# A change to a kernel

A Trainium2 kernel in raw Bass. Each change is traced through the code before it is run; then its result is given, and at the end why.

## The inputs

From the reference program:

~~~python
D_MODEL = 1024
BATCH = 1
SEQ = 256
DEPTH = 1
MEM_LEN = 256
NORM_EPS = 1e-6
SSD_HEAD_DIM = 64
SSD_HEADS = D_MODEL // SSD_HEAD_DIM
SSD_INNER = SSD_HEADS * SSD_HEAD_DIM
SSD_GROUPS = 4
SSD_HEADS_PER_GROUP = SSD_HEADS // SSD_GROUPS
SSD_STATE = 128
SSD_CONV = 4
SSD_CHUNK = 128
SSD_CONV_CH = SSD_INNER + 2 * SSD_GROUPS * SSD_STATE
FOX_HEAD_DIM = 128
FOX_HEADS = D_MODEL // FOX_HEAD_DIM
FOX_INNER = FOX_HEADS * FOX_HEAD_DIM
Q_BLOCK = 128
N_BRANCH = 2
IN_SPLITS = (SSD_INNER, SSD_CONV_CH, SSD_HEADS, FOX_INNER, FOX_INNER, FOX_INNER, FOX_HEADS, N_BRANCH * D_MODEL)
IN_COLS = sum(IN_SPLITS)
X_HEADS = 4
X_HEAD_DIM = D_MODEL // X_HEADS
N_EXPERTS = 32
TOP_K = 4
D_EXPERT = D_MODEL
SWIGLU_ALPHA = 1.702
SWIGLU_LIMIT = 7.0
EXPERT_BLOCK = 128
kernel_name = 'hybrid_ssd_fox_moe_layer'
~~~

The reference program's inputs, by name, type and shape:

~~~text
x: float32 [1, 256, 1024]
mem: float32 [1, 256, 1024]
norm_mix_g: float32 [1, 1024]
w_in: float32 [1, 1024, 8216]
conv_w: float32 [1, 4, 2048]
conv_b: float32 [1, 2048]
dt_bias: float32 [1, 16]
a_log: float32 [1, 16]
d_skip: float32 [1, 16]
ssd_norm_g: float32 [1, 1024]
w_ssd_branch: float32 [1, 1024, 1024]
b_forget: float32 [1, 8]
w_fox_branch: float32 [1, 1024, 1024]
b_gates: float32 [1, 2, 1024]
w_out: float32 [1, 1024, 1024]
norm_cross_g: float32 [1, 1024]
norm_mem_g: float32 [1, 1024]
w_cross_q: float32 [1, 1024, 1024]
w_cross_kv: float32 [1, 1024, 2048]
w_cross_o: float32 [1, 1024, 1024]
norm_ffn_g: float32 [1, 1024]
w_router: float32 [1, 1024, 32]
b_router: float32 [1, 32]
w_expert_in: float32 [1, 32, 1024, 2048]
b_expert_in: float32 [1, 32, 2048]
w_expert_out: float32 [1, 32, 1024, 1024]
b_expert_out: float32 [1, 32, 1024]
norm_final_g: float32 [1024]
~~~

## The kernel

This version passes the check below. Parts that the changes do not touch are left out, as marked.

~~~python
from contextlib import ExitStack
import numpy as np
import concourse.bass as bass
from concourse import mybir
D = 1024
S = 256
P = 128
KT = D // P
TB = S // P
SSD_H, SSD_P = 16, 64
SSD_G = 4
FOX_H = 8
X_H, X_D = 4, 256
NE, TOPK = 32, 4
DE = 1024
SLOTS = 64
MAX_EXTRA = S // SLOTS - 1
MAX_ITEMS = NE + TOPK * S // SLOTS
NI = 64
CHUNKS = 6
# ... lines 21 to 23 left out
NO_SLOT = 4096.0
# ... lines 25 to 28 left out
def layer_program(nc, x, mem, norm_mix_g, w_in, conv_w, conv_b, dt_bias, a_log, d_skip, ssd_norm_g,
# ... lines 30 to 36 left out
    def add(name, w, col0, *numbers):
# ... lines 38 to 58 left out
        return next(u for u, (a, b, _) in enumerate(units) if (a, b) == (name, n))
# ... lines 60 to 68 left out
    with ExitStack() as ctx:
        def sb(name, shape, dt=f32):
            return ctx.enter_context(nc.sbuf_tensor(name, shape, dt))
        def sem(name):
            return ctx.enter_context(nc.semaphore(name))
# ... lines 74 to 111 left out
        hT = tiles(page(22), KT)
# ... lines 113 to 126 left out
        wdf = late[:, 768:960].rearrange("p (k n) -> p k n", k=KT)
# ... lines 128 to 140 left out
        pe1x = sb("pe1x", [P, NI])
        ident = sb("ident", [P, P])
        ident_r = sb("ident_r", [24, 24], f32r)
        tri = sb("tri", [P, 384])
        c_d = sb("c_d", [P, 1])
        c_s = sb("c_s", [P, P])
# ... lines 147 to 149 left out
        wrt = sb("wrt", [P, KT, NE])
        actok = sb("actok", [P, TB, 24])
        st = sb("st", [P, TB])
        gst = sb("gst", [P, TB, SSD_G])
        mx = sb("mx", [P, 2, 2])
        warm = st[:, 0:1]
        rsum = sb("rsum", [P, 2, 2])
        rinv = sb("rinv", [P, 2, 2])
        iota = sb("iota", [P, 2, NI])
        iotai = sb("iotai", [P, 2, NI], i32)
        islot = sb("islot", [P, 2, NI])
        ifurther = sb("ifurther", [NE, 2, NI])
        fulls = sb("fulls", [NE, MAX_EXTRA])
        rowi = sb("rowi", [P, 1], i32)
        rowf = sb("rowf", [P, 1])
        tab = sb("tab", [P, 25 * 64])
        table_at = iter(range(0, 25 * 64, 64))
        def table(n, rows=P):
            at = [next(table_at) for _ in range(n)][0]
# ... lines 169 to 184 stand in the diff
        ec = sb("ec", [NE, 8])
        meta = sb("meta", [1, NI + 1], i32)
        ps = ctx.enter_context(nc.psum_tensor("ps", [P, 8, 512], f32))
        CW, CB, G_MIX, G_CROSS, G_MEM, G_FFN, G_SSD, B_GATE = 0, 64, 80, 88, 96, 104, 112, 120
# ... lines 189 to 217 left out
                                                     sem("yf_hi"), sem("yf_lo"))
        gate_sig = sem("gate_sig")
        x_psum, x_max, x_exp, x_norm = sem("x_psum"), sem("x_max"), sem("x_exp"), sem("x_norm")
# ... lines 221 to 228 stand in the diff
            sem("cnt_psum"), sem("extra_ready"), sem("off_psum"), sem("posm_ready"),
            sem("ptr_psum"), sem("ptr_ready"))
        table_ready, item_psum, item_ready, meta_ready = (
            sem("table_ready"), sem("item_psum"), sem("item_ready"), sem("meta_ready"))
        ld_b1, ld_b2 = sem("ld_b1"), sem("ld_b2")
# ... lines 234 to 237 left out
        sel_ready, sg_ready, selb_ready = sem("sel_ready"), sem("sg_ready"), sem("selb_ready")
# ... lines 239 to 256 left out
        def _(sp_):
            for half in range(2):
                cols = slice(512 * half, 512 * (half + 1))
                sp_.dma_start(xin[:, :, cols], x[0][:, cols].rearrange("(b p) d -> p b d", p=P)).then_inc(ld_xs[half], 16)
            def load(u):
                if u >= 2:
                    sp_.wait_ge(w_lo_ready, 2 * (u - 1))
                sp_.dma_start(raw_w[u % 2], units[u][2].rearrange("(k p) n -> p k n", p=P)).then_inc(w_loaded[u % 2], 16)
            def piece(n, h):
                cols = slice(PAGE * h, PAGE * (h + 1))
                sp_.dma_start(e_slot(n)[:, cols], e_chunk(n // CHUNKS, n % CHUNKS)[:, cols]).then_inc(e_loaded[n], 16)
            load(0)
            load(1)
            sp_.dma_start(memin, mem[0].rearrange("(b p) d -> p b d", p=P)).then_inc(ld_mem, 16)
            sp_.dma_start(wdf[:, :, 0:16], win[:, C_DT:C_DT + 16].rearrange("(k p) n -> p k n", p=P)).then_inc(ld_small, 16)
            sp_.dma_start(wdf[:, :, 16:24], win[:, C_F:C_F + 8].rearrange("(k p) n -> p k n", p=P)).then_inc(ld_small, 16)
            sp_.dma_start(bdf[:, 0:16], dt_bias[0].partition_broadcast(P)).then_inc(ld_small, 16)
            sp_.dma_start(bdf[:, 16:24], b_forget[0].partition_broadcast(P)).then_inc(ld_small, 16)
            sp_.dma_start(alog[:, :], a_log[0].partition_broadcast(P)).then_inc(ld_small, 16)
            sp_.dma_start(brt[:, :], b_router[0].partition_broadcast(P)).then_inc(ld_small, 16)
            sp_.dma_start(dall[:, :], d_skip[0].partition_broadcast(P)).then_inc(ld_skip, 16)
            sp_.dma_start(wrt[:, :, :], w_router[0].rearrange("(k p) n -> p k n", p=P)).then_inc(ld_small, 16)
            for u in range(2, unit("out", 3)):
                load(u)
                if u < 6:
                    rows = slice(32 * (u - 2), 32 * (u - 1))
                    sp_.dma_start(b1raw[rows, :, :], b_ein[0].rearrange("e (b h j) -> e b h j", b=2, h=2)[:, :, (u - 2) // 2, :]).then_inc(ld_b1, 16)
            sp_.wait_ge(a_lo_ready, SPLIT["merged"] + 4)
            ahead = [(0, 0), (0, 1), (1, 0), (1, 1), (2, 0), (2, 1), (6, 0), (6, 1)]
            for u in range(unit("out", 3), unit("cv", 1)):
                load(u)
                if ahead:
                    if ahead[0] == (6, 0):
                        sp_.wait_ge(a_lo_ready, SPLIT["u2"] + 4)
                    piece(*ahead.pop(0))
            load(unit("cv", 1))
            sp_.wait_ge(w_done, 2 * unit("cq", 3) + 2)
# ... lines 294 to 298 left out
            sp_.wait_ge(xo_psum, X_H)
# ... lines 300 to 305 left out
            sp_.wait_ge(w_lo_ready, 2 * NU)
            for h in range(2):
                piece(8, h)
            sp_.wait_ge(w_done, 2 * NU)
            for n in (5, 9):
                for h in range(2):
                    piece(n, h)
# ... lines 313 to 327 stand in the diff
                    e = sp_.value_load(meta[0:1, bass.ds(i, 1)], min_val=0, max_val=NE - 1)
                    for s in range(CHUNKS):
                        sp_.wait_ge(e_used, CHUNKS * i + (s - 4))
                        sp_.dma_start(e_slot(s + 5), e_chunk(e, s)).then_inc(e_loaded[s + 5], 16)
            for tb in range(TB):
                for half in range(2):
                    cols = slice(512 * half, 512 * (half + 1))
                    sp_.wait_ge(out_ready, 2 * tb + half + 1)
                    sp_.dma_start(out[0, tb * P:(tb + 1) * P, cols], outsb[:, tb, cols]).then_inc(stored, 16)
            sp_.wait_ge(stored, 16 * 2 * TB)
        @block.gpsimd
        def _(pool):
            done = [0]
            def link(ins):
                done[0] += 1
                ins.then_inc(pool_chain, 1)
                pool.wait_ge(pool_chain, done[0])
            nc.gpsimd.memset(ident[:, :], 0.0).then_inc(pool_chain, 1)
            nc.gpsimd.memset(tri[:, :], 1.0).then_inc(pool_chain, 1)
# ... lines 347 to 349 left out
            nc.gpsimd.affine_select(out=ident[:, :], in_=ident[:, :], compare_op=ALU.not_equal, fill=1.0,
# ... lines 351 to 353 left out
            for at in (0, 256):
                nc.gpsimd.affine_select(out=tri[:, at:at + P], in_=tri[:, at:at + P], compare_op=ALU.is_ge,
                                        fill=0.0, base=0, pattern=[[1, P]], channel_multiplier=-1).then_inc(consts, 1)
                nc.gpsimd.affine_select(out=fmask[:, at:at + P], in_=fmask[:, at:at + P], compare_op=ALU.is_ge,
                                        fill=MASKED, base=0, pattern=[[-1, P]], channel_multiplier=1).then_inc(consts, 1)
            nc.gpsimd.memset(c_g[:, :], 1.0 / 256).then_inc(consts, 1)
            nc.gpsimd.memset(c_s[:, :], -float(SLOTS)).then_inc(consts, 1)
            link(nc.gpsimd.iota(iotai[:, :, :], pattern=[[0, 2], [1, NI]], base=0, channel_multiplier=0))
            nc.gpsimd.tensor_copy(iota[:, :, :], iotai[:, :, :]).then_inc(consts, 1)
            link(nc.gpsimd.iota(rowi[:, :], pattern=[[0, 1]], base=0, channel_multiplier=1))
            nc.gpsimd.tensor_copy(rowf[:, :], rowi[:, :]).then_inc(consts, 1)
            nc.gpsimd.memset(xb[:, :, 0:4], 0.0).then_inc(consts, 1)
            pool.wait_ge(consts, 12)
            link(nc.gpsimd.memset(halves[:, :], 0.0))
            for h in range(2):
                rows = slice(64 * h, 64 * (h + 1))
                link(nc.gpsimd.memset(halves[rows, rows], 1.0))
            nc.gpsimd.tensor_scalar(islot[:, :, :], iota[:, :, :], -NO_SLOT, None, ALU.add).then_inc(pool_chain, 1)
            for b in range(2):
                nc.gpsimd.tensor_scalar(ifurther[:, b, :], iota[0:NE, 0, :], float(b - NE), None, ALU.add).then_inc(pool_chain, 1)
            for b in range(MAX_EXTRA):
                nc.gpsimd.memset(fulls[:, b:b + 1], float(SLOTS * (b + 1))).then_inc(pool_chain, 1)
            done[0] += 3 + MAX_EXTRA
# ... lines 377 to 384 left out
            nc.gpsimd.tensor_tensor(wrt[:, :, :], wrt[:, :, :],
                                    prm[:, G_FFN:G_FFN + KT].unsqueeze(2).to_broadcast([P, KT, NE]),
                                    ALU.mult).then_inc(wrt_ready, 1)
            pool.wait_ge(cb_ready, SSD_G)
            for h in range(SSD_H):
                pool.wait_ge(s_exp, h + 1)
                nc.gpsimd.tensor_tensor(dm[h % 4], dm[h % 4], cbm[:, h // 4, :], ALU.mult).then_inc(s_mt, 1)
            for n in range(2):
# ... lines 393 to 395 left out
                nc.gpsimd.tensor_tensor(sq[:, 0, :], sq[:, 0, :], sq[:, 1, :], ALU.add).then_inc(sq_summed, 1)
# ... lines 397 to 400 left out
        def _(pe):
            mm = nc.tensor.matmul
            idn = ident[:, :]
# ... lines 404 to 513 left out
            mm(ps[0:24, 3, 256 + P:512], af[:, 1, :], tri[:, 0:P], start=False, stop=True).then_inc(cum_psum, 1)
# ... lines 515 to 563 left out
            pe.wait_ge(gsq, KT)
# ... lines 565 to 580 left out
            for h in range(1, FOX_H + 1):
# ... lines 582 to 585 left out
                if h == 1:
                    pe.wait_ge(y_normed, KT)
# ... lines 588 to 616 left out
            for h in range(X_H + 1):
# ... lines 618 to 629 left out
                if h >= 1:
                    pe.wait_ge(x_norm, 2 * h)
                    for m in range(TB):
                        for b in range(TB):
                            at = m * S + b * P
                            last = nc.tensor.transpose(ps[:, 3, at:at + P],
                                                       xp[y % 2][:, b * S + m * P:b * S + (m + 1) * P], idn)
# ... lines 637 to 639 left out
                if h >= 1:
# ... lines 641 to 645 left out
                        for m in range(TB):
                            last = mm(ps[:, 4 + y % 2, j * S:(j + 1) * S],
                                      Vx[:, m, (2 * y + j) * P:(2 * y + j + 1) * P],
                                      xPT[:, m * S:(m + 1) * S], start=(m == 0), stop=(m == TB - 1))
# ... lines 650 to 656 stand in the diff
                    last = mm(ps[:, 4 + 2 * tb + c // 4, (c % 4) * P:(c % 4 + 1) * P],
                              hT[:, c, tb * P:(tb + 1) * P], idn, start=(c % 4 == 0), stop=False,
                              skip_group_check=True)
                    if c % 4 == 3:
                        last.then_inc(tok_psum, 1)
            def pair(n):
                pe.wait_ge(dve_drained, drained(unit("co", n))[1])
                if n == 1:
                    pe.wait_ge(wrt_ready, 1)
                    logits(0)
                if n >= 1:
                    logits(n)
# ... lines 669 to 671 left out
            project("co", 1, A_)
            pair(0)
            project("co", 2, A_)
            pair(1)
# ... lines 676 to 722 stand in the diff
                pe.wait_ge(sel_ready, 2 * i1)
                for tb in range(TB):
                    for half in range(2):
                        last = mm(ps[64 * half:64 * (half + 1), 2, :], sel[:, 64 * tb:64 * (tb + 1)],
                                  xtok[:, tb, 512 * half:512 * (half + 1)], start=(tb == 0), stop=(tb == TB - 1))
                last.then_inc(xg_psum, 1)
            def gathered_transposes(i1):
                pe.wait_ge(xg_copied, i1)
                for m in range(4):
                    at = 256 * (m // 2)
                    last = nc.tensor.transpose(ps[:, 2, m * P:(m + 1) * P], xgs[:, at + m % 2:at + 256:2], idn)
                last.then_inc(xgt_psum, 1)
            def scatter(each=None):
                for tb in range(TB):
                    for half in range(2):
                        rows = slice(64 * half, 64 * (half + 1))
                        last = mm(ps[:, 4 + 2 * tb + half, :], sgT[rows, tb * P:(tb + 1) * P], ys[rows, :],
                                  start=False, stop=bool(each), skip_group_check=True)
                    if each:
                        last.then_inc(each, 1)
# ... lines 743 to 758 stand in the diff
                for s in range(4):
                    pe.wait_ge(e_loaded[slots[s]], loads[s])
                    w = e_slot(slots[s])
                    for c in range(2):
                        for b in range(2):
                            for half in range(2):
                                at = 2048 * c + b * DE + 512 * half
# ... lines 766 to 771 stand in the diff
                gather(i + 2)
                pe.wait_ge(sg_ready, 2 * i + 2)
                for tb in range(TB):
                    last = nc.tensor.transpose(ps[:, 3, tb * P:(tb + 1) * P], sg[:, tb * P:(tb + 1) * P], idn)
                last.then_inc(sgt_psum, 1)
                pe.wait_ge(act_ready, i + 1)
                for m in range(4):
                    last = nc.tensor.transpose(ps[:, 0, m * P:(m + 1) * P], lin[:, m:512:4], idn)
                last.then_inc(at_psum, 1)
                gathered_transposes(i + 2)
                pe.wait_ge(selb_ready, i + 2)
                bias(1)
                pe.wait_ge(at_ready, i + 1)
                bias(0)
                pe.wait_ge(sgt_ready, i + 2)
                for s in range(4, 6):
                    pe.wait_ge(e_loaded[slots[s]], loads[s])
                    w = e_slot(slots[s])
                    for c in range(4):
                        for half in range(2):
                            at = D * c + 512 * half
                            last = mm(ps[64 * half:64 * (half + 1), 3, :], at_cols[:, c, s - 4, :], w[:, at:at + 512],
                                      start=(s == 4 and c == 0), stop=(s == 5 and c == 3))
                    last.then_inc(e_used if s < 5 else y_psum, 1)
            def expert(i):
                at = [CHUNKS * i + s for s in range(CHUNKS)]
                item(i, [a % SLOTS_W for a in at], [16 * (a // SLOTS_W + 2) for a in at])
            for i in range(NE // 2):
                expert(i)
            pe.wait_ge(ld_b2, 16)
            for j in range(4):
                mm(ps[:, 4 + j, :], gtT[:, (j // 2) * P:(j // 2 + 1) * P], b2[0:NE, (j % 2) * 512:(j % 2 + 1) * 512],
                   start=False, stop=False, skip_group_check=True)
            for i in range(NE // 2, NE):
                expert(i)
            with pe.If(n_items > NE):
                with pe.Fori(NE, n_items) as i:
                    item(i, range(5, 5 + CHUNKS), [16 * i - 16 * (NE - 19)] * CHUNKS)
            pe.wait_ge(y_ready, n_items + 1)
            scatter(acc_done)
        @block.scalar
        def _(act):
            A = nc.scalar.activation
            done = [0]
            def link(ins):
                done[0] += 1
                ins.then_inc(act_chain, 1)
                act.wait_ge(act_chain, done[0])
            def squares(n, src):
                for tb in range(TB):
                    A(page(21, D, D * tb), src[:, tb, :], ACT.Square, accum_out=smal[:, tb, 2:3]).then_inc(tr_squared, 1)
            def root(n):
# ... lines 824 to 827 left out
                if n < 2:
                    A(st[:, :], smal[:, :, 2], ACT.Sqrt, scale=1.0 / D, bias=eps[:, :]).then_inc(ms_root, 1)
                else:
                    A(st[:, :], ps[:, 3, 508:508 + TB], ACT.Sqrt, bias=eps[:, :]).then_inc(ms_root, 1)
            def split_weights(u):
# ... lines 833 to 835 left out
                for j in range(2):
# ... lines 837 to 839 left out
                    A(w_hi[:, p % 4, :, :], raw_w[u % 2][:, :, j * P:(j + 1) * P], ACT.Copy).then_inc(w_hi_ready, 1)
            def split_act(name, src, dst, ready, count, step):
                for j in range(4):
                    act.wait_ge(ready, count + step * (j + 1))
                    A(dst[0][:, 2 * j:2 * j + 2, :], src[:, 2 * j:2 * j + 2, :], ACT.Copy).then_inc(a_hi_ready, 1)
# ... lines 845 to 891 left out
            for n in range(8):
# ... lines 893 to 900 left out
                for c in (2 * n, 2 * n + 1):
                    A(xc[:, c, :], xb[:, c, 1:1 + S], ACT.Copy, scale=prm[:, CW + c:CW + c + 1]).then_inc(conv_begun, 1)
# ... lines 903 to 927 left out
            def exps(h):
                act.wait_ge(f_score, 4 * h + 4)
                t = ft[h % 2]
                A(t[:, 0:P], t[:, 0:P], ACT.Exp, bias=mx[:, h % 2, 0:1], accum_out=rsum[:, h % 2, 0:1]).then_inc(f_exp, 1)
                A(t[:, P:384], t[:, P:384], ACT.Exp, bias=mx[:, h % 2, 1:2], accum_out=rsum[:, h % 2, 1:2]).then_inc(f_exp, 1)
# ... lines 933 to 941 left out
            for h in range(1, FOX_H + 1):
# ... lines 943 to 951 left out
                A(PT, ps[:, 3, 0:384], ACT.Copy).then_inc(pt_copied, 1)
# ... lines 953 to 956 left out
                A(C_[0][:, y, :], ps[:, 5, 0:S], ACT.Copy).then_inc(yf_hi, 1)
# ... lines 958 to 963 left out
            for n in range(4):
# ... lines 965 to 969 left out
                A(A_[0][:, 2 * n:2 * n + 2, :], merged[:, 2 * n:2 * n + 2, :], ACT.Copy).then_inc(a_hi_ready, 1)
            step("ck", 0)
            act.wait_ge(ld_b1, 64)
            A(b1p[:, :, :], b1raw[:, :, :], ACT.Copy).then_inc(b1_rounded, 1)
            def pair_square(name, n):
                act.wait_ge(dve_drained, drained(unit(name, n))[1])
                A(sq[:, 2 * n:2 * n + 2, :], hT[:, 2 * n:2 * n + 2, :], ACT.Square).then_inc(squared, 1)
# ... lines 977 to 988 left out
            for h in range(X_H + 1):
                y = h - 1
                if h < X_H:
# ... lines 992 to 994 left out
                    for b in range(TB):
                        A(xp[h % 2][:, S * b:S * (b + 1)], ps[:, 6 + h % 2, S * b:S * (b + 1)], ACT.Exp,
                          bias=mx[:, h % 2, b:b + 1], accum_out=rsum[:, h % 2, b:b + 1]).then_inc(x_exp, 1)
                if h >= 1:
# ... lines 999 to 1001 left out
                    A(xPT, ps[:, 3, :], ACT.Copy).then_inc(xpt_copied, 1)
                if h < X_H:
                    step("cv", h)
                if h >= 1:
                    act.wait_ge(xo_psum, y + 1)
                    A(A_[0][:, 2 * y:2 * y + 2, :].rearrange("p a b -> p (a b)"), ps[:, 4 + y % 2, :], ACT.Copy).then_inc(ox_hi, 1)
# ... lines 1008 to 1013 left out
            def tokens(tb):
                for half in range(2):
                    act.wait_ge(tok_psum, 2 * half + 2)
                    A(xtok[:, tb, 512 * half:512 * (half + 1)], ps[:, 4 + 2 * tb + half, :], ACT.Copy,
# ... lines 1018 to 1035 stand in the diff
                act.wait_ge(glu_ready, i + 1)
                A(sig, glu, ACT.Sigmoid, scale=ALPHA).then_inc(sig_ready, 1)
                gathered_copy(i + 2)
                act.wait_ge(sgt_psum, i + 1)
                A(sgT, ps[:, 3, 0:S], ACT.Copy).then_inc(sgt_ready, 1)
                act.wait_ge(at_psum, i + 1)
                A(actT, ps[:, 0, :], ACT.Copy).then_inc(at_ready, 1)
                act.wait_ge(y_psum, i + 1)
                A(ys, ps[:, 3, :], ACT.Copy).then_inc(y_ready, 1)
            A(warm, eps[:, :], ACT.Sqrt)
            for tb in range(TB):
                act.wait_ge(acc_done, tb + 1)
                A(outsb[:, tb, :], ps[:, 4 + 2 * tb:6 + 2 * tb, :].rearrange("p a b -> p (a b)"), ACT.Square,
                  accum_out=smal[:, tb, 2:3]).then_inc(f_sq, 1)
                act.wait_ge(f_sq, tb + 1)
                A(smal[:, tb, 3:4], smal[:, tb, 2:3], ACT.Sqrt, scale=1.0 / D, bias=eps[:, :]).then_inc(f_root, 1)
        @block.vector
        def _(dve):
            V_ = nc.vector
            done = [0]
            def link(ins):
                done[0] += 1
                ins.then_inc(dve_chain, 1)
                dve.wait_ge(dve_chain, done[0])
            def inverse(n):
                dve.wait_ge(ms_root, n + 1)
                V_.reciprocal(st[:, :], st[:, :]).then_inc(st_ready, 1)
            def split_act(name, src, dst, j):
                dve.wait_ge(a_hi_ready, SPLIT[name] + j + 1)
                pair = slice(2 * j, 2 * j + 2)
                V_.tensor_tensor(dst[1][:, pair, :], src[:, pair, :], dst[0][:, pair, :].bitcast(f32),
                                 ALU.subtract).then_inc(a_lo_ready, 1)
            def apply_norm(n, src, dst, gain, name=None, pair=None):
                dve.wait_ge(ms_rows, n + 1)
                for c in range(KT):
                    ins = V_.scalar_tensor_tensor(out=dst[:, c, :], in0=src[:, c, :],
                                                  scalar=prm[:, gain + c:gain + c + 1], in1=ps[:, 3, 0:S],
                                                  op0=ALU.mult, op1=ALU.mult)
                    if name and c % 2 == 1 and c < KT - 1:
# ... lines 1075 to 1087 left out
            def split_weights(u):
                if u == NU:
                    return
                for j in range(2):
                    p = 2 * u + j
                    dve.wait_ge(w_hi_ready, p + 1)
                    V_.tensor_tensor(w_lo[:, p % 4, :, :], raw_w[u % 2][:, :, j * P:(j + 1) * P],
                                     w_hi[:, p % 4, :, :].bitcast(f32), ALU.subtract).then_inc(w_lo_ready, 1)
# ... lines 1096 to 1098 left out
            def drain(name, n):
# ... lines 1100 to 1114 left out
                elif name == "ssd":
                    ins = V_.tensor_tensor(merged[:, pair, :], two, gate[:, pair, :], ALU.mult)
                elif name == "fox":
                    link(V_.tensor_tensor(mtmp[:, pair, :], two, gate[:, 8 + 2 * n:10 + 2 * n, :], ALU.mult))
                    ins = V_.tensor_tensor(merged[:, pair, :], merged[:, pair, :], mtmp[:, pair, :], ALU.add)
                else:
                    ins = V_.tensor_tensor(hT[:, pair, :], hT[:, pair, :], two, ALU.add)
# ... lines 1122 to 1135 left out
            def conv(n):
                pair = (2 * n, 2 * n + 1)
                for tap in range(1, 4):
                    for c in pair:
# ... lines 1140 to 1143 left out
                        ins = V_.scalar_tensor_tensor(out=xc[:, c, :], in0=xb[:, c, 1 + tap:1 + tap + S],
# ... lines 1145 to 1176 left out
            V_.scalar_tensor_tensor(out=af[:, :, 16:24], in0=raw[:, :, 16:24], scalar=0.0, in1=sp[:, :, 16:24],
                                    op0=ALU.min, op1=ALU.subtract).then_inc(df_ready, 1)
            for j in range(4):
                tb, half = j // 2, j % 2
                dve.wait_ge(xdt_psum, j + 1)
                V_.tensor_tensor(xdt[:, tb, 512 * half:512 * (half + 1)].rearrange("p (h e) -> p h e", e=64),
                                 ps[:, 4 + j, :].rearrange("p (h e) -> p h e", e=64),
                                 dt[:, tb, 8 * half:8 * half + 8].unsqueeze(2).to_broadcast([P, 8, 64]),
                                 ALU.mult).then_inc(xdt_ready, 1)
# ... lines 1186 to 1189 left out
            V_.tensor_tensor(acT[1][:, :], ps[0:24, 3, 256:512], acT[0][:, :].bitcast(f32), ALU.subtract).then_inc(cum_ready, 1)
            for g in range(SSD_G):
                dve.wait_ge(cb_psum, g + 1)
                V_.tensor_tensor(cbm[:, g, :], ps[:, 4 + g, 0:384], tri[:, :], ALU.mult).then_inc(cb_ready, 1)
# ... lines 1194 to 1196 left out
            V_.tensor_copy(ident_r[:, :], ident[0:24, 0:24]).then_inc(cum_ready, 1)
            for h in range(SSD_H + 3):
                if h < SSD_H:
# ... lines 1200 to 1202 left out
                    V_.tensor_scalar(dm[h % 4][:, 0:S], ps[:, 4 + h % 2, 0:S], actok[:, 0, h:h + 1], 0.0,
                                     ALU.subtract, ALU.min).then_inc(s_diff, 1)
                    V_.tensor_scalar(dm[h % 4][:, S:384], ps[:, 4 + h % 2, P:S], actok[:, 1, h:h + 1], 0.0,
                                     ALU.subtract, ALU.min).then_inc(s_diff, 1)
                if h in SSD_FILL:
                    step(*SSD_FILL[h])
                if h >= 3 and h % 2 == 1:
                    c = (h - 3) // 2
                    dve.wait_ge(sy_psum, 2 * c + 2)
                    V_.scalar_tensor_tensor(out=ytmp[c % 2], in0=xc[:, c, :], scalar=dsk[:, c:c + 1],
                                            in1=ps[:, 6 + c % 2, 0:S], op0=ALU.mult, op1=ALU.add).then_inc(y_read, 1)
                    dve.wait_ge(y_read, c + 1)
                    V_.tensor_tensor(zs[:, c, :], ytmp[c % 2], zs[:, c, :], ALU.mult).then_inc(gated, 1)
            def scores(h):
# ... lines 1217 to 1225 left out
                V_.scalar_tensor_tensor(out=t[:, 0:P], in0=sc[:, 0:P], scalar=actok[:, 0, r:r + 1], in1=negc[:, 0:P],
                                        op0=ALU.add, op1=ALU.add).then_inc(f_score, 1)
                V_.scalar_tensor_tensor(out=t[:, P:384], in0=sc[:, P:384], scalar=actok[:, 1, r:r + 1],
                                        in1=negc[:, P:384], op0=ALU.add, op1=ALU.add).then_inc(f_score, 1)
# ... lines 1230 to 1232 left out
            def probabilities(h):
                t = ft[h % 2]
                dve.wait_ge(f_exp, 2 * h + 2)
                link(V_.reciprocal(rinv[:, h % 2, :], rsum[:, h % 2, :]))
                V_.tensor_scalar(t[:, 0:P], t[:, 0:P], rinv[:, h % 2, 0:1], None, ALU.mult).then_inc(f_norm, 1)
                V_.tensor_scalar(t[:, P:384], t[:, P:384], rinv[:, h % 2, 1:2], None, ALU.mult).then_inc(f_norm, 1)
# ... lines 1239 to 1243 left out
            V_.reciprocal(gst[:, :, :], gst[:, :, :]).then_inc(gst_ready, 1)
# ... lines 1245 to 1247 left out
            for c in range(KT):
                g = c // 2
                V_.scalar_tensor_tensor(out=zs[:, c, :], in0=zs[:, c, :], scalar=prm[:, G_SSD + c:G_SSD + c + 1],
                                        in1=ps[:, 3 + 2 * (g // 2), (g % 2) * S:(g % 2) * S + S],
                                        op0=ALU.mult, op1=ALU.mult).then_inc(y_normed, 1)
            for h in range(1, FOX_H + 1):
# ... lines 1254 to 1266 left out
                V_.tensor_tensor(C_[1][:, y, :], ps[:, 5, 0:S], C_[0][:, y, :].bitcast(f32), ALU.subtract).then_inc(yf_lo, 1)
# ... lines 1268 to 1279 left out
            split_act("merged", merged, A_, 3)
            step("ck", 0)
            dve.wait_ge(b1_rounded, 1)
# ... lines 1283 to 1288 stand in the diff
            inverse(2)
            drain("ck", 1)
            dve.wait_ge(ms_rows, 3)
            def norm_pair(j):
                for c in (2 * j, 2 * j + 1):
                    ins = V_.scalar_tensor_tensor(out=uT[:, c, :], in0=hT[:, c, :], scalar=prm[:, G_CROSS + c:G_CROSS + c + 1],
                                                  in1=ps[:, 3, 0:S], op0=ALU.mult, op1=ALU.mult)
# ... lines 1296 to 1310 left out
            for h in range(X_H + 1):
                if h < X_H:
# ... lines 1313 to 1316 left out
                    link(V_.reciprocal(rinv[:, h % 2, :], rsum[:, h % 2, :]))
                    for b in range(TB):
                        t = xp[h % 2][:, S * b:S * (b + 1)]
                        V_.tensor_scalar(t, t, rinv[:, h % 2, b:b + 1], None, ALU.mult).then_inc(x_norm, 1)
                    step("cv", h)
                if h >= 1:
                    y = h - 1
                    dve.wait_ge(ox_hi, h)
                    V_.tensor_tensor(A_[1][:, 2 * y:2 * y + 2, :].rearrange("p a b -> p (a b)"), ps[:, 4 + y % 2, :],
                                     A_[0][:, 2 * y:2 * y + 2, :].rearrange("p a b -> p (a b)").bitcast(f32),
# ... lines 1327 to 1339 stand in the diff
                last = V_.max(v8[:, tb, :], lg[:, tb, :])
            link(last)
            V_.tensor_scalar(smal[:, :, 0], v8[:, :, 0], -1.0, None, ALU.mult).then_inc(top_ready, 1)
            for tb in range(TB):
                last = V_.max_index(i8[:, tb, :], v8[:, tb, :], lg[:, tb, :])
            link(last)
            link(V_.tensor_copy(i8f[:, :, :], i8[:, :, :]))
            for tb in range(TB):
                last = V_.tensor_tensor(chosen[:, tb, :, :], iota[:, 0, 0:NE].unsqueeze(1).to_broadcast([P, TOPK, NE]),
                                        i8f[:, tb, 0:TOPK].unsqueeze(2).to_broadcast([P, TOPK, NE]), ALU.is_equal)
            link(last)
# ... lines 1351 to 1389 stand in the diff
                                     ALU.is_equal).then_inc(sel_ready, 1)
            def bias_row(i):
                V_.tensor_scalar(selb[:, :], halves[:, :], pe1x[:, bass.ds(i, 1)], None, ALU.mult).then_inc(selb_ready, 1)
            def gathered_columns(i1):
                dve.wait_ge(xgt_psum, i1)
                V_.tensor_tensor(xgT.rearrange("p (m a j) -> p m a j", m=4, a=2),
# ... lines 1396 to 1413 stand in the diff
                    V_.tensor_scalar(sg[:, P * tb:P * (tb + 1)], islot[:, :, :].rearrange("p a b -> p (a b)"),
                                     ipos[:, tb, bass.ds(i, 1)], igate[:, tb, bass.ds(i, 1)],
                                     ALU.is_equal, ALU.mult).then_inc(sg_ready, 1)
# ... lines 1417 to 1420 left out
                V_.scalar_tensor_tensor(out=lin, in0=lin, scalar=1.0, in1=glu, op0=ALU.add, op1=ALU.mult).then_inc(dve_chain, 1)
                dve.wait_ge(dve_chain, 2 * i + (done[0] + 2))
                dve.wait_ge(sig_ready, i + 1)
# ... lines 1424 to 1429 stand in the diff
                V_.reciprocal(smal[:, tb, 1:2], smal[:, tb, 3:4]).then_inc(f_inverse, 1)
                dve.wait_ge(f_inverse, tb + 1)
                for half in range(2):
                    cols = slice(512 * half, 512 * (half + 1))
                    V_.scalar_tensor_tensor(out=outsb[:, tb, cols], in0=ps[:, 4 + 2 * tb + half, :], scalar=smal[:, tb, 1:2],
                                            in1=gfin[:, cols], op0=ALU.mult, op1=ALU.mult).then_inc(out_ready, 1)
# ... lines 1436 to 1452 left out
~~~

## The check

Each version is built for the chip and then run in the instruction-level simulator with its race detector on. The run must end, and the outputs must be finite and agree with the reference within bounds. A version can fail by a data race, a semaphore race, a deadlock, NaN or inf, wrong values, a read of memory that it has not written, or a refusal by the build. The simulator fills memory that was never written with NaN and refuses most reads of bytes that still belong to an earlier tile.

## Change 1, to the kernel above

~~~diff
--- before.py
+++ after.py
@@ -169,16 +169,19 @@
             return tab[0:rows, at:at + 64 * n]
         def by_block(ap):
             return ap.rearrange("p (b n) -> p b n", b=TB)
-        lg, em, msk, gt, posm = (by_block(table(1)) for _ in range(5))
+        lg, em, msk = (by_block(table(1)) for _ in range(3))
         chosen_at = table(4)
         chosen = chosen_at.rearrange("p (b k e) -> p b k e", b=TB, k=TOPK)
-        posT, lgT = chosen_at[0:NE, :], table(4, NE)
+        posT = chosen_at[0:NE, :]
         pe2, pb2 = table(1, NE), table(1, NE)
         v8, i8f = (tiles(ap, TB) for ap in (lambda t: (t[:, 0:16], t[:, 16:32]))(table(1)))
+        table(6)
         b2 = tab[:, 0:16 * 64]
         gtT, pe1 = table(4, NE), table(1, NE)
         ipos = by_block(table(2))
         igate = by_block(table(2))
+        posm, gt = ipos[:, :, 0:NE], igate[:, :, 0:NE]
+        further = slice(NE, NI)
         sel = wrt[:, 0:4, :].rearrange("p k n -> p (k n)")
         i8 = sb("i8", [P, TB, 8], u32)
         smal = sb("smal", [P, TB, 4])
@@ -221,8 +224,7 @@
         xpt_psum, xpt_copied, xo_psum, ox_hi, ox_lo = (sem("xpt_psum"), sem("xpt_copied"),
                                                        sem("xo_psum"), sem("ox_hi"), sem("ox_lo"))
         tok_psum, tok_ready = sem("tok_psum"), sem("tok_ready")
-        wrt_ready, lgt_psum, lgt_ready, pos_psum, gt_ready = (
-            sem("wrt_ready"), sem("lgt_psum"), sem("lgt_ready"), sem("pos_psum"), sem("gt_ready"))
+        wrt_ready, pos_psum, gt_ready = sem("wrt_ready"), sem("pos_psum"), sem("gt_ready")
         lg_psum, lg_ready, top_ready, ex_ready, msk_ready = (
             sem("lg_psum"), sem("lg_ready"), sem("top_ready"), sem("ex_ready"), sem("msk_ready"))
         cnt_psum, extra_ready, off_psum, posm_ready, ptr_psum, ptr_ready = (
@@ -313,15 +315,17 @@
             sp_.wait_ge(ms_psum, 2)
             for h in range(2):
                 piece(10, h)
-            sp_.wait_ge(item_psum, 2)
-            sp_.dma_start(b2[0:NE, :], b_eout[0]).then_inc(ld_b2, 16)
             sp_.wait_ge(b1_ready, 2)
             sp_.dma_start(gfin, norm_final_g.partition_broadcast(P)).then_inc(ld_g, 16)
             for n in range(CHUNKS * NE - SLOTS_W):
                 at = n + SLOTS_W
                 sp_.wait_ge(e_used, n + 2)
                 sp_.dma_start(e_slot(at % SLOTS_W), e_chunk(at // CHUNKS, at % CHUNKS)).then_inc(e_loaded[at % SLOTS_W], 16)
+                if n == 4 * CHUNKS:
+                    sp_.wait_ge(item_psum, 1)
+                    sp_.dma_start(b2[0:NE, :], b_eout[0]).then_inc(ld_b2, 16)
             sp_.wait_ge(meta_ready, 1)
+            sp_.wait_ge(item_ready, 1)
             n_items = sp_.value_load(meta[0:1, NI:NI + 1], min_val=NE, max_val=MAX_ITEMS)
             with sp_.If(n_items > NE):
                 with sp_.Fori(NE, n_items) as i:
@@ -650,7 +654,9 @@
                     last.then_inc(xo_psum, 1)
             def logits(n):
                 for c in (2 * n, 2 * n + 1):
-                    last = mm(ps[0:NE, 0, 0:S], wrt[:, c, :], hT[:, c, :], start=(c == 0), stop=(c == KT - 1))
+                    for tb in range(TB):
+                        last = mm(ps[:, 0, 2 * NE + NE * tb:2 * NE + NE * (tb + 1)], hT[:, c, tb * P:(tb + 1) * P], wrt[:, c, :],
+                                  start=(c == 0 and tb == 0), stop=(c == KT - 1), skip_group_check=True)
                 return last
             def by_token(c):
                 for tb in range(TB):
@@ -676,47 +682,41 @@
             project("co", 3, A_)
             pair(2)
             pe.wait_ge(dve_drained, drained(unit("co", 3))[1])
-            logits(3).then_inc(lgt_psum, 1)
+            logits(3).then_inc(lg_psum, 1)
             mean_squares(squared, 4, 2)
             by_token(6)
-            pe.wait_ge(lgt_ready, 1)
-            for tb in range(TB):
-                last = nc.tensor.transpose(ps[:, 1, NE * tb:NE * (tb + 1)], lgT[:, tb * P:(tb + 1) * P], ident[0:NE, 0:NE])
-            last.then_inc(lg_psum, 1)
             by_token(7)
             def keep_clock(bank, n):
                 for _ in range(n):
                     mm(ps[:, bank, 0:S], idn, tri[:, 0:S], start=True, stop=True)
-            keep_clock(0, 8)
+            keep_clock(2, 4)
             pe.wait_ge(msk_ready, 1)
-            mm(ps[0:NE, 2, 0:1], msk[:, 0, :], tri[:, P:P + 1], start=True, stop=False)
-            mm(ps[0:NE, 2, 0:1], msk[:, 1, :], tri[:, P:P + 1], start=False, stop=True).then_inc(cnt_psum, 1)
             mm(ps[:, 0, 0:NE], tri[:, 0:P], msk[:, 0, :], start=True, stop=True)
             mm(ps[:, 0, NE:2 * NE], tri[:, P:2 * P], msk[:, 0, :], start=True, stop=False)
             mm(ps[:, 0, NE:2 * NE], tri[:, 0:P], msk[:, 1, :], start=False, stop=True).then_inc(pos_psum, 1)
-            pe.wait_ge(extra_ready, 1)
-            mm(ps[0:NE, 1, 0:1], tri[0:NE, 0:NE], ec[:, 1:2], start=True, stop=True)
-            mm(ps[0:1, 1, 1:2], tri[0:NE, P:P + 1], ec[:, 1:2], start=True, stop=True).then_inc(off_psum, 1)
-            pe.wait_ge(posm_ready, 1)
-            for tb in range(TB):
-                last = nc.tensor.transpose(ps[0:NE, 2, tb * P:(tb + 1) * P], posm[:, tb, :], idn)
-            last.then_inc(ptr_psum, 1)
-            keep_clock(0, 1)
-            pe.wait_ge(gt_ready, 1)
-            for tb in range(TB):
-                last = nc.tensor.transpose(ps[0:NE, 3, tb * P:(tb + 1) * P], gt[:, tb, :], idn)
-            last.then_inc(ptr_psum, 1)
-            keep_clock(0, 3)
-            pe.wait_ge(table_ready, 1)
-            pe.wait_ge(ptr_ready, 1)
-            for tb in range(TB):
-                mm(ps[:, 0, 128 + NI * tb:128 + NI * (tb + 1)], posT[:, tb * P:(tb + 1) * P], pe1[:, :], start=True, stop=False)
-                last = mm(ps[:, 0, 128 + NI * tb:128 + NI * (tb + 1)], c_s[0:NE, :], pb2[:, :], start=False, stop=True)
-            last.then_inc(item_psum, 1)
-            pe.wait_ge(ptr_ready, 2)
-            for tb in range(TB):
-                mm(ps[:, 1, 256 + NI * tb:256 + NI * (tb + 1)], gtT[:, tb * P:(tb + 1) * P], pe1[:, :], start=True, stop=True)
-            mm(ps[0:1, 1, 384:384 + NI], rowf[0:NE, :], pe1[:, :], start=True, stop=True).then_inc(item_psum, 1)
+            mm(ps[0:NE, 3, 0:1], msk[:, 0, :], tri[:, P:P + 1], start=True, stop=False)
+            mm(ps[0:NE, 3, 0:1], msk[:, 1, :], tri[:, P:P + 1], start=False, stop=True).then_inc(cnt_psum, 1)
+            def offsets():
+                pe.wait_ge(extra_ready, 1)
+                mm(ps[0:NE, 3, 0:1], tri[0:NE, 0:NE], ec[:, 1:2], start=True, stop=True)
+                mm(ps[0:1, 3, 1:2], tri[0:NE, P:P + 1], ec[:, 1:2], start=True, stop=True).then_inc(off_psum, 1)
+            def further_rows():
+                pe.wait_ge(table_ready, 1)
+                for n, table_ in enumerate((posm, gt)):
+                    if n:
+                        pe.wait_ge(gt_ready, 1)
+                    for tb in range(TB):
+                        last = nc.tensor.transpose(ps[0:NE, 3, S * n + tb * P:S * n + (tb + 1) * P], table_[:, tb, :], idn)
+                last.then_inc(ptr_psum, 1)
+            def further_items():
+                pe.wait_ge(ptr_ready, 2)
+                for tb in range(TB):
+                    o = ps[:, 3, 256 + NE * tb:256 + NE * (tb + 1)]
+                    mm(o, posT[:, tb * P:(tb + 1) * P], pe1[:, further], start=True, stop=False)
+                    mm(o, c_s[0:NE, :], pb2[:, further], start=False, stop=True)
+                for tb in range(TB):
+                    mm(ps[:, 3, 320 + NE * tb:320 + NE * (tb + 1)], gtT[:, tb * P:(tb + 1) * P], pe1[:, further], start=True, stop=True)
+                mm(ps[0:1, 3, 384:384 + NI], rowf[0:NE, :], pe1[:, :], start=True, stop=True).then_inc(item_psum, 1)
             xg_cols = xgT.rearrange("p (m a j) -> p m a j", m=4, a=2)
             at_cols = actT.rearrange("p (m a j) -> p m a j", m=4, a=2)
             def gather(i1):
@@ -743,16 +743,15 @@
                 return last
             def bias(b):
                 mm(ps[:, b, :], selb[:, :], b1p[:, b, :], start=True, stop=False, skip_group_check=True)
+            pe.wait_ge(tok_ready, 4)
             gather(1)
-            keep_clock(3, 2)
+            offsets()
             gathered_transposes(1)
             pe.wait_ge(b1_ready, 2)
-            pe.wait_ge(tok_ready, 4)
-            pe.wait_ge(item_ready, 2)
-            pe.wait_ge(meta_ready, 1)
             pe.wait_ge(selb_ready, 1)
             for b in range(2):
                 bias(b)
+            pe.wait_ge(meta_ready, 1)
             n_items = pe.value_load(meta[0:1, NI:NI + 1], min_val=NE, max_val=MAX_ITEMS)
             def item(i, slots, loads):
                 pe.wait_ge(xgt_ready, i + 1)
@@ -766,6 +765,11 @@
                                 last = mm(ps[64 * half:64 * (half + 1), b, :], xg_cols[:, 2 * (s % 2) + c, s // 2, :],
                                           w[:, at:at + 512], start=False, stop=(s == 3 and c == 1), skip_group_check=True)
                     last.then_inc(h_psum if s == 3 else e_used, 2 if s == 0 else 1)
+                    if type(i) is int and i == 0:
+                        if s == 1:
+                            further_rows()
+                        elif s == 2:
+                            further_items()
                 pe.wait_ge(y_ready, i + 1)
                 pe.wait_ge(sgt_ready, i + 1)
                 scatter().then_inc(e_used, 1)
@@ -1018,18 +1022,22 @@
                       scale=st[:, tb:tb + 1]).then_inc(tok_ready, 1)
             act.wait_ge(st_ready, 4)
             tokens(0)
+            tokens(1)
             act.wait_ge(top_ready, 1)
             for tb in range(TB):
                 A(em[:, tb, :], lg[:, tb, :], ACT.Exp, bias=smal[:, tb, 0:1]).then_inc(ex_ready, 1)
-            tokens(1)
-            act.wait_ge(ptr_psum, 1)
-            A(posT[:, :], ps[0:NE, 2, 0:S], ACT.Copy).then_inc(ptr_ready, 1)
-            act.wait_ge(ptr_psum, 2)
-            A(gtT[:, :], ps[0:NE, 3, 0:S], ACT.Copy).then_inc(ptr_ready, 1)
             def gathered_copy(i1):
                 act.wait_ge(xg_psum, i1)
                 A(xgs, ps[:, 2, :], ACT.Copy).then_inc(xg_copied, 1)
             gathered_copy(1)
+            act.wait_ge(ptr_psum, 1)
+            A(posT[:, :], ps[0:NE, 3, 0:S], ACT.Copy).then_inc(ptr_ready, 1)
+            A(gtT[:, :], ps[0:NE, 3, S:2 * S], ACT.Copy).then_inc(ptr_ready, 1)
+            act.wait_ge(item_psum, 1)
+            act.wait_ge(gt_ready, 1)
+            A(ipos[:, :, further], ps[:, 3, 256:320].rearrange("p (a b) -> p a b", a=2), ACT.Copy)
+            A(igate[:, :, further], ps[:, 3, 320:384].rearrange("p (a b) -> p a b", a=2), ACT.Copy)
+            A(meta[0:1, 0:NI], ps[0:1, 3, 384:384 + NI], ACT.Copy).then_inc(item_ready, 1)
             act.wait_ge(meta_ready, 1)
             n_items = act.value_load(meta[0:1, NI:NI + 1], min_val=NE, max_val=MAX_ITEMS)
             with act.Fori(0, n_items) as i:
@@ -1283,6 +1291,9 @@
             for at in (32, 96):
                 rows = slice(at, at + 32)
                 V_.tensor_tensor(b1p[rows, :, :], b1raw[rows, :, :], b1p[rows, :, :].bitcast(f32), ALU.subtract).then_inc(b1_ready, 1)
+            for g in range(4):
+                last = V_.tensor_copy(pe1x[32 * g:32 * (g + 1), 0:NE], ident[0:NE, 0:NE])
+            link(last)
             for n in range(4):
                 step("out", n)
             split_weights(unit("ck", 2))
@@ -1327,13 +1338,11 @@
                                      ALU.subtract).then_inc(ox_lo, 1)
             for n in range(4):
                 step("co", n)
-            dve.wait_ge(lgt_psum, 1)
-            V_.tensor_copy(lgT[:, :], ps[0:NE, 0, 0:S]).then_inc(lgt_ready, 1)
             inverse(3)
             dve.wait_ge(lg_psum, 1)
             dve.wait_ge(st_ready, 4)
             for tb in range(TB):
-                last = V_.scalar_tensor_tensor(out=lg[:, tb, :], in0=ps[:, 1, NE * tb:NE * (tb + 1)], scalar=st[:, tb:tb + 1],
+                last = V_.scalar_tensor_tensor(out=lg[:, tb, :], in0=ps[:, 0, 2 * NE + NE * tb:2 * NE + NE * (tb + 1)], scalar=st[:, tb:tb + 1],
                                                in1=brt[:, :], op0=ALU.mult, op1=ALU.add)
             link(last)
             for tb in range(TB):
@@ -1351,39 +1360,6 @@
             for tb in range(TB):
                 last = V_.tensor_reduce(msk[:, tb, :], chosen[:, tb, :, :].rearrange("p k e -> p e k"), AX.X, ALU.add)
             last.then_inc(msk_ready, 1)
-            dve.wait_ge(cnt_psum, 1)
-            link(V_.tensor_copy(ec[:, 0:1], ps[0:NE, 2, 0:1]))
-            V_.scalar_tensor_tensor(out=ec[:, 4:4 + MAX_EXTRA], in0=fulls[:, :], scalar=ec[:, 0:1], in1=tri[0:NE, P:P + MAX_EXTRA],
-                                    op0=ALU.is_lt, op1=ALU.mult, accum_out=ec[:, 1:2]).then_inc(extra_ready, 1)
-            dve.wait_ge(pos_psum, 1)
-            dve.wait_ge(msk_ready, 1)
-            V_.scalar_tensor_tensor(out=posm[:, :, :], in0=msk[:, :, :], scalar=-(NO_SLOT + 1.0),
-                                    in1=ps[:, 0, 0:2 * NE].rearrange("p (a b) -> p a b", a=2),
-                                    op0=ALU.mult, op1=ALU.add).then_inc(posm_ready, 1)
-            dve.wait_ge(ex_ready, 2)
-            for tb in range(TB):
-                last = V_.scalar_tensor_tensor(out=gt[:, tb, :], in0=em[:, tb, :], scalar=1.0, in1=msk[:, tb, :],
-                                               op0=ALU.mult, op1=ALU.mult, accum_out=smal[:, tb, 1:2])
-            link(last)
-            link(V_.reciprocal(smal[:, :, 1], smal[:, :, 1]))
-            for tb in range(TB):
-                last = V_.tensor_scalar(gt[:, tb, :], gt[:, tb, :], smal[:, tb, 1:2], None, ALU.mult)
-            last.then_inc(gt_ready, 1)
-            dve.wait_ge(extra_ready, 1)
-            dve.wait_ge(off_psum, 1)
-            V_.tensor_scalar(meta[0:1, NI:NI + 1], ps[0:1, 1, 1:2], float(NE), None, ALU.add)
-            V_.tensor_copy(ec[:, 3:4], ps[0:NE, 1, 0:1])
-            link(V_.tensor_tensor(ec[:, 2:3], ps[0:NE, 1, 0:1], ec[:, 1:2], ALU.subtract))
-            link(V_.tensor_scalar(pe2[:, :], ifurther[:, 0, :], ec[:, 3:4], None, ALU.is_lt))
-            link(V_.scalar_tensor_tensor(out=pe2[:, :], in0=ifurther[:, 0, :], scalar=ec[:, 2:3], in1=pe2[:, :],
-                                         op0=ALU.is_ge, op1=ALU.mult))
-            V_.scalar_tensor_tensor(out=pb2[:, :], in0=ifurther[:, 1, :], scalar=ec[:, 2:3], in1=pe2[:, :],
-                                    op0=ALU.subtract, op1=ALU.mult)
-            V_.tensor_tensor(pe1[:, :], pe2[:, :], ident[0:NE, 0:NI], ALU.add).then_inc(table_ready, 1)
-            dve.wait_ge(item_psum, 1)
-            V_.tensor_copy(ipos[:, :, :], ps[:, 0, 128:256].rearrange("p (a b) -> p a b", a=2)).then_inc(item_ready, 1)
-            dve.wait_ge(item_ready, 1)
-            dve.wait_ge(table_ready, 1)
             def selection(i, i1):
                 for tb in range(TB):
                     V_.tensor_scalar(sel[:, 64 * tb:64 * (tb + 1)], islot[:, 0, :], ipos[:, tb, bass.ds(i, 1)], None,
@@ -1396,18 +1372,46 @@
                                  ps[:, 2, :].rearrange("p (m a j) -> p m a j", m=4, a=2),
                                  prm[:, 136:144].rearrange("p (m a) -> p m a", m=4).unsqueeze(3).to_broadcast([P, 4, 2, SLOTS]),
                                  ALU.mult).then_inc(xgt_ready, 1)
+            dve.wait_ge(pos_psum, 1)
+            dve.wait_ge(msk_ready, 1)
+            V_.scalar_tensor_tensor(out=posm, in0=msk[:, :, :], scalar=-(NO_SLOT + 1.0),
+                                    in1=ps[:, 0, 0:2 * NE].rearrange("p (a b) -> p a b", a=2),
+                                    op0=ALU.mult, op1=ALU.add).then_inc(posm_ready, 1)
+            dve.wait_ge(posm_ready, 1)
             selection(0, 1)
+            bias_row(0)
+            dve.wait_ge(cnt_psum, 1)
+            link(V_.tensor_copy(ec[:, 0:1], ps[0:NE, 3, 0:1]))
+            V_.scalar_tensor_tensor(out=ec[:, 4:4 + MAX_EXTRA], in0=fulls[:, :], scalar=ec[:, 0:1], in1=tri[0:NE, P:P + MAX_EXTRA],
+                                    op0=ALU.is_lt, op1=ALU.mult, accum_out=ec[:, 1:2]).then_inc(extra_ready, 1)
+            gathered_columns(1)
+            dve.wait_ge(extra_ready, 1)
+            dve.wait_ge(off_psum, 1)
+            V_.tensor_scalar(meta[0:1, NI:NI + 1], ps[0:1, 3, 1:2], float(NE), None, ALU.add).then_inc(meta_ready, 1)
+            V_.tensor_copy(ec[:, 3:4], ps[0:NE, 3, 0:1])
+            link(V_.tensor_tensor(ec[:, 2:3], ps[0:NE, 3, 0:1], ec[:, 1:2], ALU.subtract))
+            link(V_.tensor_scalar(pe2[:, :], ifurther[:, 0, :], ec[:, 3:4], None, ALU.is_lt))
+            link(V_.scalar_tensor_tensor(out=pe2[:, :], in0=ifurther[:, 0, :], scalar=ec[:, 2:3], in1=pe2[:, :],
+                                         op0=ALU.is_ge, op1=ALU.mult))
+            V_.scalar_tensor_tensor(out=pb2[:, :], in0=ifurther[:, 1, :], scalar=ec[:, 2:3], in1=pe2[:, :],
+                                    op0=ALU.subtract, op1=ALU.mult)
+            V_.tensor_tensor(pe1[:, :], pe2[:, :], ident[0:NE, 0:NI], ALU.add).then_inc(table_ready, 1)
+            dve.wait_ge(table_ready, 1)
             for g in range(4):
-                last = V_.tensor_copy(pe1x[32 * g:32 * (g + 1), :], pe1[:, :])
+                V_.tensor_copy(pe1x[32 * g:32 * (g + 1), further], pe1[:, further])
+            dve.wait_ge(ex_ready, 2)
+            for tb in range(TB):
+                last = V_.scalar_tensor_tensor(out=gt[:, tb, :], in0=em[:, tb, :], scalar=1.0, in1=msk[:, tb, :],
+                                               op0=ALU.mult, op1=ALU.mult, accum_out=smal[:, tb, 1:2])
             link(last)
-            bias_row(0)
-            dve.wait_ge(item_psum, 2)
-            V_.tensor_copy(igate[:, :, :], ps[:, 1, 256:384].rearrange("p (a b) -> p a b", a=2)).then_inc(item_ready, 1)
-            V_.tensor_copy(meta[0:1, 0:NI], ps[0:1, 1, 384:384 + NI]).then_inc(meta_ready, 1)
+            link(V_.reciprocal(smal[:, :, 1], smal[:, :, 1]))
+            for tb in range(TB):
+                last = V_.tensor_scalar(gt[:, tb, :], gt[:, tb, :], smal[:, tb, 1:2], None, ALU.mult)
+            last.then_inc(gt_ready, 1)
+            dve.wait_ge(gt_ready, 1)
             dve.wait_ge(meta_ready, 1)
-            gathered_columns(1)
             n_items = dve.value_load(meta[0:1, NI:NI + 1], min_val=NE, max_val=MAX_ITEMS)
-            with dve.Fori(0, n_items) as i:
+            def item(i):
                 dve.wait_ge(xg_psum, i + 1)
                 selection(i + 1, i + 2)
                 for tb in range(TB):
@@ -1424,6 +1428,10 @@
                 V_.tensor_tensor(lin, lin, sig, ALU.mult).then_inc(act_ready, 1)
                 bias_row(i + 1)
                 gathered_columns(i + 2)
+            item(0)
+            dve.wait_ge(item_ready, 1)
+            with dve.Fori(1, n_items) as i:
+                item(i)
             dve.wait_ge(ld_g, 16)
             for tb in range(TB):
                 dve.wait_ge(f_root, tb + 1)
~~~

### Trace

1. Hunks in order.
 - Tables: `lgT` goes. `posm, gt` become columns 0..31 of `ipos`, `igate`. `table(6)` pads.
 - Semaphores: `lgt_psum`, `lgt_ready` go.
 - SP: the `b2` load moves to n == 24 behind `item_psum` 1. `gfin` no longer follows `item_psum` 2. A wait on `item_ready` 1 is added.
 - PE: logits go straight to token layout in bank 0, columns 64..127. Counts and offsets move to bank 3. Further-item work moves into item 0, in bank 3.
 - ACT: `tokens(1)` is earlier. ACT copies `posT`, `gtT` and the further columns.
 - DVE: `pe1x` is filled in two parts, the routing is reordered, and item 0 is peeled.

2. Do the tables fit? lg, em, msk take 0..2, chosen 3..6, pe2 7, pb2 8, v8/i8f 9, and the pad 10..15. `b2` covers 0..15. gtT is 16..19, pe1 20, ipos 21..22, igate 23..24. That makes 25 of 25, and `b2` overlaps neither ipos nor igate.

3. Could the `b2` DMA overwrite live tables? It waits for `item_psum` 1, given by the last matmul of `further_items`. That follows `ptr_ready` 2, hence `ptr_psum`, hence `gt_ready` and `table_ready`. The readers of em, msk, pe2, pb2 and posT are all finished. PE needs `ld_b2` only before expert 16, while n = 24 needs `e_used` 26, reached in the first few items. No cycle.

4. Are columns 0..31 right without the matmul? For i < 32, `ifurther` is i-32, below `ec[:, 2:3]` >= 0, so pe2 is 0 and pe1 is the identity. The old product was `posm` itself. `pe1x[..., 0:NE]` from `ident` is the same identity, linked before `bias_row(0)`. Equal values.

5. Logits: c=0, tb=0 starts and clears the bank's bits. tb=1, c=0 has start False and finds clear bits in columns 96..127, so it overwrites; c=1..7 add. The Trainium skill (PSUM page) states this rule for groups on disjoint columns of one bank. The old accumulation also stayed in bank 0 across the `project` calls, so no start there could intervene. DVE reads bank 0 after `lg_psum`, while PE runs `keep_clock(2, 4)` elsewhere. PE touches bank 0 again after `msk_ready`, later than that read.

6. Counts: bank 3 was last read by ACT's root (508..509). That leads through `ms_root`, `st_ready` 4 and `top_ready` work to `msk_ready`, which PE waits for. `offsets()` overwrites column 0 after `extra_ready`, given after the linked copy of `ps[0:NE, 3, 0:1]`. Ordered.

7. Does the reordered start deadlock?
 - DVE: posm, `selection(0, 1)`, `bias_row(0)`, cnt, extra, then `gathered_columns(1)` waiting for `xgt_psum` 1.
 - PE: gather, offsets (extra is already given), then the transposes after `xg_copied` 1.
 - ACT: tokens need only `tok_psum` 4, then `top_ready`, then `gathered_copy(1)`.
 All three advance. In item 0, PE at s=1 waits for `table_ready` and `gt_ready`, both of which DVE gives before item(0). At s=2 it waits for `ptr_ready` 2, which ACT gives before its loop. No cycle.

8. Bias writes banks 0 and 1 after `selb_ready` 1. DVE's bank 0 read of posm precedes that through `posm_ready`. Bank 1 has no new reader. The further work uses bank 3, so the open groups in banks 0 and 1 keep their bits.

9. Are all `ipos`, `igate` and `meta` bytes written before use? item(0) reads columns 0 and 1, from posm and gt. The `item_ready` 1 wait precedes item(1); the largest index is n_items <= 48, inside 64. SP waits for `item_ready` before reading ids. The count word is separate and `meta_ready` covers it. The chain threshold `2 * i + (done[0] + 2)` uses a `done[0]` that the printed part of item does not change, so peeling keeps the numbers.

10. Bank 3 during item 0: when may PE write it after `further_items`? ACT waits for `item_psum` 1, then reads `ps[:, 3, 256:320]`, `ps[:, 3, 320:384]` and `ps[0:1, 3, 384:384 + NI]`, ending with `item_ready` 1. PE meanwhile runs s=3, waits for `y_ready` 1 and `sgt_ready` 1, scatters, gathers behind `sel_ready` 4, waits for `sg_ready` 2, and transposes into `ps[:, 3, tb * P:(tb + 1) * P]`.

11. Does one of those waits cover the ACT reads? Item 0's own ACT increments bring `sgt_ready` and `y_ready` to 2, since PE later waits for `sgt_ready, i + 2`; values of 1 come from earlier, in unprinted lines. `sel_ready` 4 and `sg_ready` 2 come from DVE's item(0), which waits for `xg_psum` 1 but for `item_ready` only after item(0). `xg_copied` 1 precedes the ACT reads. PE never waits for `item_ready` now; the removed `pe.wait_ge(item_ready, 2)` was the kind of wait that closed this.

12. Byte overlap: the transposes fill columns 0..255 and ACT reads 256..447, so the bytes are disjoint. The full-bank write of `ps[..., 3, :]` follows `at_ready` 1, which ACT gives after those reads. The bank and quadrants are nevertheless the same. The Trainium skill (PSUM page) says a TensorE write against a ScalarE read there collides even at disjoint columns, and asks for guarding by bank.

13. By time, s=3 has eight 512-column matmuls plus scatter and gather before the transposes, against three short ACT copies. Actual overlap is unlikely, so only an ordering-based bank check would report it.

14. Forecast: values, waits and space hold. The one fault found is the unordered pair on bank 3 in item 0, ACT's further-item reads against the `sg` transposes. It is possible rather than certain to be reported, since the bytes differ and the time gap is wide. A bank-level race report is slightly more likely than a pass.

Verdict before the run: it fails with a data race (chance of passing: 46 in 100).

### Result

The version failed with a data race.

~~~text
PsumBankConflict: PSUM bank conflict (core 0): PE WRITE(ps) and the earlier Activation READ(ps) both use PSUM bank 3, partitions 0-31, and nothing orders them: the earlier instruction is Activation instruction #326 and engine PE is only synchronized with Activation instructions through #323.
Prior Instruction I-7901 : ACT Activation out=[dt.int32@meta_set:[[65, 1], [1, 64]]] in=[dt.float32@ps_set+1920:[[4096, 1], [1, 64]], 0, 1, 0] func=ActivationFunctionType.Copy  update:S[item_ready]++1
Current Instruction I-4452 :  PE Matmult wait:S[sg_ready]>=2 out=[dt.float32@ps_set+1536:[[4096, 128], [1, 128]]] in=[dt.float32@ident_set:[[128, 128], [1, 128]], dt.float32@arena_set+28416:[[51200, 128], [1, 128]]] start_tensor_calc=True stop_tensor_calc=True is_transpose=True tile_size=(128, 128) tile_position=(0, 0) 
~~~

## Trying a fix

Steps 10 to 12 found this: Activation #326 is the `meta` copy from bank 3, column 384, which increments `item_ready`; PE, synchronized only through #323, then transposes `sg` into bank 3. PE needs `item_ready` 1 before that first write.

~~~diff
--- before.py
+++ after.py
@@ -775,4 +775,6 @@
                 scatter().then_inc(e_used, 1)
                 gather(i + 2)
+                if type(i) is int and i == 0:
+                    pe.wait_ge(item_ready, 1)
                 pe.wait_ge(sg_ready, 2 * i + 2)
                 for tb in range(TB):
~~~

The `meta` copy is the last of the three ACT reads and carries `item_ready`, so the wait orders all of them before the transposes and every later PE write to bank 3. ACT reaches it after `item_psum` 1, already given at s == 2, and `gt_ready`, which needs nothing from these transposes, so no cycle closes. No space changes. The remaining risk is a later fault that the early stop hid, perhaps in the peeled item or the moved `b2` load. Chance of passing: 87 in 100.

The patched version passed the check.

The pass confirms that `item_ready` 1, placed before item 0's `sg` transposes, closes the race without a deadlock or wrong values; the patched version was not run on a chip. The patch cures the fault by ordering ACT's reads before PE's write. It gives up only the overlap of those reads with the transposes in item 0, and keeps the rest of the change. Later items get no added instruction.

## Why change 1 failed

The deciding rule, in the Trainium skill's PSUM page, is that two engines' accesses are kept apart by bank and quadrant, whatever the columns.

In the earlier kernel, ACT's bank 3 `gtT` read was closed by PE's `ptr_ready` 2 wait, and DVE's item table reads in banks 0 and 1 by `item_ready` 2 and `meta_ready` 1.

On a chip, overlapping accesses would raise `PSUM_COLLISION` and could return wrong data; whether they overlap was not run.

The trace in hindsight. Steps 10 to 12 decided it. Step 7 has two slips, both harmless. "tokens need only `tok_psum` 4" is false: ACT also has `act.wait_ge(st_ready, 4)` before them. "extra is already given" is not established: DVE gives `extra_ready` after waiting for `pos_psum` and `cnt_psum`, both of which PE gives before `gather(1)`, so it will arrive, but may arrive later. In step 13 the time gap is a guess that no run measured. Step 6 on the last bank 3 reader and step 11 on the first `y_ready` and `sgt_ready` increments rest partly on left-out lines. The patched version's pass settles the doubts on space, deadlock and values under the check.

To carry over. When a change moves PSUM accesses or drops completion waits, list the next accesses by any other engine, reads included, to the same bank and quadrants, at any column, and find the wait or chain of waits that puts each after the earlier access.
